# A change to a kernel

A Trainium2 kernel in Tile for eight cores. Each change is traced through the code before it is run; then its result is given, and at the end why.

## The inputs

From the reference program:

~~~python
D_MODEL = 1024
BATCH = 1
SEQ = 512
DEPTH = 2
F32 = jnp.float32
N_MIXERS = 4
N_META = 16
EXPAND = 2
D_INNER = EXPAND * D_MODEL
RMS_EPS = 1e-6
LN_EPS = 1e-5
ROPE_THETA = 10000.0
Q_BLOCK = 128
HY_SHORT = 3
HY_EMB = 33
HY_BANDS = (HY_EMB - 1) // 2
HY_HIDDEN = 64
HY_SHORT_DECAY_PCT = 0.3
HY_LONG_DECAY_PCT = 1.5
HY_DECAY_TARGET = 1e-2
HY_FILTER_EPS = 1e-6
DA_HEAD_DIM = 64
DA_V_DIM = 2 * DA_HEAD_DIM
DA_HEADS = D_INNER // DA_V_DIM
DA_QK = DA_HEADS * 2 * DA_HEAD_DIM
DA_NORM_EPS = 1e-5
GDN_HEAD_DIM = 128
GDN_V_HEADS = D_INNER // GDN_HEAD_DIM
GDN_K_HEADS = GDN_V_HEADS // 2
GDN_QK = GDN_K_HEADS * GDN_HEAD_DIM
GDN_SHORT = 3
GDN_CHUNK = 64
CF_WIDTH = 31
N_A = (DEPTH + 3) // N_MIXERS
N_B = (DEPTH + 2) // N_MIXERS
N_C = (DEPTH + 1) // N_MIXERS
N_D = DEPTH // N_MIXERS
kernel_name = "hybrid_bidir_interleaved_encoder"
~~~

The reference program's inputs, by name, type and shape, before any split over the cores:

~~~text
x: bfloat16 [1, 512, 1024]
meta: bfloat16 [16, 1024]
norm_pre: bfloat16 [2, 1024]
norm_post: bfloat16 [2, 1024]
hy_w_in: bfloat16 [1, 1024, 8192]
hy_b_in: bfloat16 [1, 8192]
hy_conv_w: bfloat16 [1, 3, 6144]
hy_conv_b: bfloat16 [1, 6144]
hy_f_w1: bfloat16 [1, 33, 64]
hy_f_b1: bfloat16 [1, 64]
hy_f_w2: bfloat16 [1, 64, 64]
hy_f_b2: bfloat16 [1, 64]
hy_f_w3: bfloat16 [1, 64, 64]
hy_f_b3: bfloat16 [1, 64]
hy_f_w4: bfloat16 [1, 64, 4096]
hy_f_freq: bfloat16 [1, 64]
hy_skip: bfloat16 [1, 2048]
hy_w_out: bfloat16 [1, 2048, 1024]
da_w_in: bfloat16 [1, 1024, 8192]
da_lambda: bfloat16 [1, 4, 64]
da_subln: bfloat16 [1, 128]
da_w_out: bfloat16 [1, 2048, 1024]
gdn_w_in: bfloat16 [0, 1024, 6208]
gdn_conv_w: bfloat16 [0, 3, 4096]
gdn_a_log: bfloat16 [0, 2, 16]
gdn_dt_bias: bfloat16 [0, 2, 16]
gdn_o_norm: bfloat16 [0, 128]
gdn_w_out: bfloat16 [0, 2048, 1024]
cf_w_in: bfloat16 [0, 1024, 6144]
cf_b_in: bfloat16 [0, 6144]
cf_dw_w: bfloat16 [0, 31, 2048]
cf_dw_b: bfloat16 [0, 2048]
cf_ln_g: bfloat16 [0, 2048]
cf_ln_b: bfloat16 [0, 2048]
cf_w_out: bfloat16 [0, 2048, 1024]
cf_b_out: bfloat16 [0, 1024]
~~~

## The kernel

This version passes the check below.

~~~python
import contextlib
import math
import numpy as np
import ml_dtypes
from concourse import mybir
import concourse.bass as bass
AF = mybir.ActivationFunctionType
OP = mybir.AluOpType
AX = mybir.AxisListType
BF = mybir.dt.bfloat16
F32 = mybir.dt.float32
GROUPS = [list(range(8))]
T = 528
NM = 16
NX = 512
NFFT = 2 * T
NF = T + 1
D = 1024
CH = 256
LAM_INIT = 0.8 - 0.6 * math.exp(-0.3)
MAGIC = 12582912.0
def input_shard_spec():
    return {
        "hy_w_out": (None, ("core_a", "core_b", "hbm"), None),
        "da_w_out": (None, ("core_a", "core_b", "hbm"), None),
    }
def _tables():
    bf = ml_dtypes.bfloat16
    idx = np.arange(NF, dtype=np.int64)
    ang = 2.0 * np.pi * ((idx[:, None] * idx[None, :]) % NFFT) / NFFT
    cs = np.stack([np.cos(ang), np.sin(ang)], axis=1)
    main = np.ascontiguousarray(cs[:512, :, :T].reshape(4, 128, 2, T).transpose(1, 0, 2, 3)).astype(bf)
    ktail = np.ascontiguousarray(cs[512:T, :, :512]).astype(bf)
    ftail = np.ascontiguousarray(cs[512:, :, :T].transpose(1, 0, 2).reshape(34, T)).astype(bf)
    fcol = np.zeros((640, 2, 17))
    fcol[:T] = cs[:T, :, 512:]
    fcol = np.ascontiguousarray(fcol.reshape(5, 128, 34).transpose(1, 0, 2)).astype(bf)
    tl = np.linspace(0.0, 1.0, T, dtype=np.float32)[:, None].astype(np.float64)
    w = 2.0 * math.pi * np.arange(T)[:, None] / T
    bands = np.linspace(1e-4, 15.0, 16, dtype=np.float32)[None, :].astype(np.float64)
    z = np.concatenate([tl, np.cos(bands * w), -np.sin(bands * w)], axis=1).T
    z2 = np.zeros((97, 272), np.float32)
    z2[0:33] = np.concatenate([z[:, 0:256], z[:, 512:528]], axis=1)
    z2[64:97] = np.concatenate([z[:, 256:512], z[:, 512:528]], axis=1)
    mx = math.log(1e-2) / 0.3
    mn = math.log(1e-2) / 1.5
    deltas = np.abs(np.linspace(mn, mx, 2048, dtype=np.float32)).astype(np.float64)
    dec = np.zeros((640, 2048))
    dec[:T] = np.exp(-tl * deltas[None, :])
    dec = np.ascontiguousarray(dec.reshape(5, 128, 8, 256).transpose(2, 1, 0, 3)).astype(bf)
    wrow = np.full(17, 2.0 / NFFT)
    wrow[16] = 1.0 / NFFT
    pc = np.full((128, 4), 2.0 / NFFT, np.float32)
    pc[0, 0] = 1.0 / NFFT
    order = np.concatenate([np.concatenate([16 + r * 64 + np.arange(64), 2 * r + np.arange(2)]) for r in range(8)])
    inv = 10000.0 ** (-np.arange(0, 64, 2, dtype=np.float64) / 64)
    a = order[None, :] * inv[:, None]
    c, s = np.cos(a), np.sin(a)
    cosk = np.concatenate([c, c, c, c], axis=0)
    sink = np.concatenate([-s, s, -s, s], axis=0)
    xcols = np.concatenate([r * 66 + b * 16 + np.arange(16) for b in range(4) for r in range(8)])
    cosq, sinq = cosk[:, xcols] * 0.125, sink[:, xcols] * 0.125
    rope = np.concatenate([cosk, sink, cosq, sinq], axis=1).astype(bf)
    ident = np.eye(128)
    perm = np.zeros((128, 128))
    for p in range(128):
        perm[p ^ 32, p] = 1.0
    pi = np.arange(128)
    fold = (pi[:, None] % 32 == pi[None, :] % 32).astype(np.float32)
    sel = np.zeros((128, 2, 32))
    for p in range(128):
        for b in range(2):
            sel[p, b, b * 16 + p % 16] = 1.0
    mats = np.concatenate([ident, perm, np.ones((128, 128)), sel.reshape(128, 64)], axis=1).astype(bf)
    cf = np.zeros((128, 4 + 34 + 128 + 272), np.float32)
    cf[:, 0:4] = pc
    cf[:, 4:38] = np.concatenate([wrow, wrow])[None, :]
    cf[:, 38:166] = fold
    cf[:97, 166:] = z2
    return main, ktail, ftail, fcol, dec, cf, rope, mats
def kernel(tc, ins, outs):
    nc = tc.nc
    V, A, P, PE, SP = nc.vector, nc.scalar, nc.gpsimd, nc.tensor, nc.sync
    out = outs[0]
    ins = {k: v[tuple(slice(None) for _ in v.shape)] for k, v in ins.items()}
    main_np, ktail_np, ftail_np, fcol_np, dec_np, cf_np, rope_np, mats_np = _tables()
    d_main = nc.inline_tensor(main_np, name="c_dft")
    d_ktail = nc.inline_tensor(ktail_np, name="c_dftk")
    d_ftail = nc.inline_tensor(ftail_np, name="c_dftf")
    d_fcol = nc.inline_tensor(fcol_np, name="c_dftc")
    d_dec = nc.inline_tensor(dec_np, name="c_dec")
    d_cf = nc.inline_tensor(cf_np, name="c_cf")
    d_rope = nc.inline_tensor(rope_np, name="c_rope")
    d_mats = nc.inline_tensor(mats_np, name="c_mats")
    phase = {"pre": None, "acts": []}
    def nosync(frm, to, why):
        tc.add_manual_dep(frm, to.name, mybir.DependencyInfo(mybir.DependencyClass.NoSync, mybir.DependencyReason.SCHED_ONLY), reason=why)
    def table(name):
        pre = A.preload_act_table_set(name).ins
        if phase["pre"] is not None:
            nosync(pre, phase["pre"], "table order")
        for i in phase["acts"]:
            nosync(pre, i, "table order")
        phase["pre"], phase["acts"] = pre, []
    def tact(*args, **kw):
        i = A.activation(*args, **kw).ins
        nosync(i, phase["pre"], "table order")
        phase["acts"].append(i)
        return i
    spid = SP.partition_id()
    ppid = P.partition_id()
    stack = contextlib.ExitStack()
    pstk = contextlib.ExitStack()
    with tc.sbuf_pool(name="cst", bufs=1) as cst:
        pools = {}
        def psum_split(nm, nsm, tagp):
            pstk.close()
            pools["mm"] = pstk.enter_context(tc.psum_pool(name="mm" + tagp, bufs=nm))
            pools["sm"] = pstk.enter_context(tc.psum_pool(name="sm" + tagp, bufs=nsm))
        psum_split(3, 2, "a")
        def mm_tile(shape, dt=F32):
            return pools["mm"].tile(shape, dt, name="mmt", tag="mmt")
        def sm_tile(shape, dt=F32):
            return pools["sm"].tile(shape, dt, name="smt", tag="smt")
        hp = stack.enter_context(tc.sbuf_pool(name="hy", bufs=1))
        x = ins["x"]
        table("natural_log_exp_and_others")
        xt = hp.tile([128, 4, D], BF, name="xt")
        xm = hp.tile([NM, D], BF, name="xm")
        mats = cst.tile([128, 448], BF, name="mats")
        cf = cst.tile([128, 438], F32, name="cf")
        w1l = hp.tile([33, 64], BF, name="w1l")
        w23l = hp.tile([64, 2, 64], BF, name="w23l")
        w1f = hp.tile([97, 128], F32, name="w1f")
        w23f = hp.tile([128, 2, 128], F32, name="w23f")
        w4 = hp.tile([128, 2, 2, CH], BF, name="w4")
        prn = hp.tile([16, 128], BF, name="prn")
        prm = hp.tile([4, 128], BF, name="prm")
        prow = hp.tile([17, 256], BF, name="prow")
        prl = hp.tile([17, 128], BF, name="prl")
        dec = hp.tile([128, 5, CH], BF, name="dec")
        ktab = hp.tile([128, 2, 512], BF, name="ktab")
        itab = hp.tile([128, T], BF, name="itab")
        V.memset(w1f[:], 0.0)
        V.memset(w23f[:], 0.0)
        V.memset(w4[:], 0.0)
        V.memset(ktab[:], 0.0)
        V.memset(itab[:], 0.0)
        R_B1, R_FR = 0, 3
        R_BIN, R_CW, R_CB, R_SK = 0, 4, 13, 16
        SP.dma_start(out=xm[:], in_=ins["meta"])
        for a in range(4):
            SP.dma_start(out=xt[:, a, :], in_=x[0, a * 128:(a + 1) * 128, :])
        A.dma_start(out=prn[:], in_=ins["norm_pre"].rearrange("l (k p) -> (l k) p", p=128))
        A.dma_start(out=mats[:], in_=d_mats[:])
        P.dma_start(out=w1l[:], in_=ins["hy_f_w1"][0])
        P.dma_start(out=w23l[:, 0, :], in_=ins["hy_f_w2"][0])
        P.dma_start(out=w23l[:, 1, :], in_=ins["hy_f_w3"][0])
        for r, nme in ((0, "hy_f_b1"), (1, "hy_f_b2"), (2, "hy_f_b3"), (3, "hy_f_freq")):
            P.dma_start(out=prm[r:r + 1, :].rearrange("r (h k) -> r h k", h=2), in_=ins[nme].unsqueeze(1).broadcast_to([1, 2, 64]))
        psl = bass.ds(ppid * CH, CH)
        P.dma_start(out=prow[R_BIN:R_BIN + 4, :], in_=ins["hy_b_in"].rearrange("o (s c) -> (o s) c", s=4)[:, psl])
        P.dma_start(out=prow[R_CW:R_CW + 9, :], in_=ins["hy_conv_w"][0].rearrange("j (s c) -> (j s) c", s=3)[:, psl])
        P.dma_start(out=prow[R_CB:R_CB + 3, :], in_=ins["hy_conv_b"].rearrange("o (s c) -> (o s) c", s=3)[:, psl])
        P.dma_start(out=prow[R_SK:R_SK + 1, :], in_=ins["hy_skip"][:, psl])
        P.dma_start(out=cf[:], in_=d_cf[:])
        pc = cf[:, 0:4]
        wrow = cf[:, 4:38]
        fold = cf[:, 38:166]
        z2 = cf[0:97, 166:438]
        win = hp.tile([128, 4, 8, CH], BF, name="win")
        tab = hp.tile([128, 4, 2, T], BF, name="tab")
        fcol = hp.tile([128, 5, 34], BF, name="fcol")
        ssl = bass.ds(spid * CH, CH)
        wsrc = ins["hy_w_in"][0].rearrange("(k p) (s c) -> s p k c", p=128, s=4)
        def load_win(s):
            for hk in range(2):
                SP.dma_start(out=win[:, s, 4 * hk:4 * hk + 4, :], in_=wsrc[s, :, 4 * hk:4 * hk + 4, ssl])
        load_win(2)
        load_win(1)
        for h in range(2):
            SP.dma_start(out=w4[64 * h:64 * h + 64, h, :, :],
                         in_=ins["hy_f_w4"][0].rearrange("k (d c) -> k d c", d=2)[:, :, ssl])
        SP.dma_start(out=dec[:], in_=d_dec[bass.ds(spid, 1)].rearrange("o p k c -> (o p) k c"))
        load_win(0)
        SP.dma_start(out=fcol[:], in_=d_fcol[:])
        SP.dma_start(out=ktab[0:16], in_=d_ktail[:])
        for k in range(4):
            SP.dma_start(out=tab[:, k, :, :], in_=d_main[:, k, :, :])
        SP.dma_start(out=itab[0:34, :], in_=d_ftail[:])
        load_win(3)
        SP.dma_start(out=prl[0:16, :], in_=ins["norm_post"].rearrange("l (k p) -> (l k) p", p=128))
        SP.dma_start(out=prl[16:17, :], in_=ins["da_subln"])
        hown = cst.tile([66, D], BF, name="hown")
        SP.dma_start(out=hown[0:64, :], in_=x[0, bass.ds(spid * 64, 64), :])
        SP.dma_start(out=hown[64:66, :], in_=ins["meta"][bass.ds(spid * 2, 2), :])
        wout = cst.tile([128, 2, D], BF, name="wout")
        SP.dma_start(out=wout[:], in_=ins["hy_w_out"][0].rearrange("(k p) n -> p k n", p=128))
        dwin = cst.tile([128, 4, 8, CH], BF, name="dwin")
        dsrc = ins["da_w_in"][0].rearrange("(k p) (s c) -> s p k c", p=128, s=4)
        for s in range(4):
            for hk in range(2):
                SP.dma_start(out=dwin[:, s, 4 * hk:4 * hk + 4, :], in_=dsrc[s, :, 4 * hk:4 * hk + 4, ssl])
        rope = cst.tile([128, 2080], BF, name="rope")
        SP.dma_start(out=rope[:], in_=d_rope[:])
        dwout = cst.tile([128, 2, D], BF, name="dwout")
        SP.dma_start(out=dwout[:], in_=ins["da_w_out"][0].rearrange("(k p) n -> p k n", p=128))
        lamb = cst.tile([128, 4, 64], BF, name="lamb")
        SP.dma_start(out=lamb[:], in_=ins["da_lambda"].rearrange("o a b -> o (a b)").broadcast_to([128, 256]).rearrange("p (a b) -> p a b", a=4))
        gpf = cst.tile([128, 256], BF, name="gpf")
        for g in range(4):
            SP.dma_start(out=gpf[32 * g:32 * g + 32, :], in_=ins["norm_post"][1:2, 256 * g:256 * g + 256].broadcast_to([32, 256]))
        ident = mats[:, 0:128]
        perm = mats[:, 128:256]
        ones = mats[:, 256:384]
        sel = mats[:, 384:448].rearrange("p (b t) -> p b t", b=2)
        def columns(rows, n, nm):
            prp = sm_tile([128, n], BF)
            PE.transpose(prp[:], rows, ident[:n, :n])
            c_ = cst.tile([128, n], F32, name=nm)
            V.tensor_copy(out=c_[:], in_=prp[:])
            return c_
        gpre = columns(prn[:], 16, "gpre")
        eps6 = cst.tile([128, 1], F32, name="eps6")
        V.memset(eps6[:], 1e-6)
        gfull = hp.tile([128, 8, 128], BF, name="gfull")
        V.tensor_copy(out=gfull[:], in_=gpre[:, 0:8].unsqueeze(2).broadcast_to([128, 8, 128]))
        yT = hp.tile([128, 8, T], BF, name="yT")
        sst = hp.tile([128, 5], F32, name="sst")
        rst = hp.tile([128, 5], F32, name="rst")
        V.memset(sst[:], 1.0)
        junk = hp.tile([128, D], BF, name="junk")
        junk2 = hp.tile([128, D], BF, name="junk2")
        xn = hp.tile([128, 5, D], BF, name="xn")
        parm = None
        for grp in ((0, 1, 2), (3, 4)):
            for a in grp:
                n = NM if a == 0 else 128
                src = xm[:] if a == 0 else xt[:, a - 1, :]
                if a in (0, 1, 4):
                    A.activation(junk[:n], src, AF.Square, accum_out=sst[:n, a:a + 1])
                else:
                    V.scalar_tensor_tensor(junk2[:n], src, 1.0, src, OP.mult, OP.mult, accum_out=sst[:n, a:a + 1])
            gs = slice(grp[0], grp[-1] + 1)
            tact(rst[:, gs], sst[:, gs], AF.Ln, bias=eps6[:], scale=1.0 / D)
            tact(rst[:, gs], rst[:, gs], AF.Exp, scale=-0.5)
            for a in grp:
                n = NM if a == 0 else 128
                src = xm[:] if a == 0 else xt[:, a - 1, :]
                if a in (2, 4):
                    A.activation(xn[:n, a, :], src, AF.Copy, scale=rst[:n, a:a + 1])
                else:
                    V.tensor_scalar(xn[:n, a, :], src, rst[:n, a:a + 1], None, OP.mult)
                ps = sm_tile([128, 8, 128], BF)
                for k in range(8):
                    PE.transpose(ps[:, k, 0:n], xn[:n, a, k * 128:(k + 1) * 128], ident[:n, :n])
                c0 = 0 if a == 0 else NM + (a - 1) * 128
                V.tensor_tensor(yT[:, :, c0:c0 + n], ps[:, :, 0:n], gfull[:, :, 0:n], OP.mult)
        parm = columns(prm[:], 4, "parm")
        def col(r, h):
            return par[h][:, r:r + 1]
        table("silu_and_others")
        for h in range(2):
            V.tensor_copy(out=w1f[64 * h:64 * h + 33, 64 * h:64 * h + 64], in_=w1l[:])
            V.tensor_copy(out=w23f[64 * h:64 * h + 64, :, 64 * h:64 * h + 64], in_=w23l[:])
        fsc = hp.tile([128, 4], F32, name="fsc")
        V.tensor_scalar_mul(fsc[:, 3:4], parm[:, R_FR:R_FR + 1], 1.0 / (2.0 * math.pi))
        for i in range(3):
            V.tensor_tensor(fsc[:, i:i + 1], fsc[:, 3:4], parm[:, R_B1 + i:R_B1 + i + 1], OP.mult)
        hd_prev = None
        hdn3 = hp.tile([128, 272], BF, name="hdn3")
        for i in range(3):
            ps = sm_tile([128, 272])
            if i == 0:
                PE.matmul(ps[:], lhsT=w1f[:], rhs=z2, start=True, stop=True)
            else:
                PE.matmul(ps[:], lhsT=w23f[:, i - 1, :], rhs=hd_prev[:], start=True, stop=True)
            a_ = hp.tile([128, 272], F32, name=f"fa{i}")
            k_ = hp.tile([128, 272], F32, name=f"fk{i}")
            V.tensor_scalar(a_[:], ps[:], fsc[:, 3:4], fsc[:, i:i + 1], OP.mult, OP.add)
            V.tensor_scalar(k_[:], a_[:], MAGIC, MAGIC, OP.add, OP.subtract)
            V.tensor_tensor(a_[:], a_[:], k_[:], OP.subtract)
            if i < 2:
                hd_prev = hp.tile([128, 272], F32, name=f"fh{i}")
                tact(hd_prev[:], a_[:], AF.Sin, scale=2.0 * math.pi * (1.0 - 2.0 ** -21))
            else:
                tact(hdn3[:], a_[:], AF.Sin, scale=2.0 * math.pi * (1.0 - 2.0 ** -21))
        par = [columns(prow[:, 128 * h:128 * h + 128], 17, f"par{h}") for h in range(2)]
        filt = hp.tile([128, 5, 2, CH], BF, name="filt")
        fab = hp.tile([128, 5, 2, CH], BF, name="fab")
        hsd = hp.tile([128, 5, 2, CH], BF, name="hsd")
        hcol = [(0, 0), (0, 128), (1, 0), (1, 128), (0, 256)]
        P.memset(fab[:, 4], 0.0)
        P.memset(hsd[:, 4], 0.0)
        for k in range(5):
            n = 128 if k < 4 else NM
            h, c0 = hcol[k]
            ps = sm_tile([128, 2, CH])
            PE.matmul(ps[:n].rearrange("p a b -> p (a b)"), lhsT=hdn3[:, c0:c0 + n],
                      rhs=w4[:, h].rearrange("p a b -> p (a b)"), start=True, stop=True)
            V.tensor_tensor(filt[:n, k], ps[:n], dec[:n, k, :].unsqueeze(1).broadcast_to([n, 2, CH]), OP.mult)
            A.activation(fab[:n, k], filt[:n, k], AF.Abs)
            if k == 0:
                V.memset(filt[0:1, 0, 1, :], 0.0)
            V.tensor_tensor(hsd[:n, k, 0], filt[:n, k, 0], filt[:n, k, 1], OP.add)
            V.tensor_tensor(hsd[:n, k, 1], filt[:n, k, 0], filt[:n, k, 1], OP.subtract)
        rn = hp.tile([128, 2], F32, name="rn")
        def filt_norm():
            ps = sm_tile([128, 2])
            for h in range(2):
                i = 0
                for k in range(5):
                    for d in range(2):
                        PE.matmul(ps[:, h:h + 1], lhsT=fab[:, k, d, h * 128:(h + 1) * 128], rhs=ones[:, 0:1],
                                  start=(i == 0), stop=(i == 9))
                        i += 1
            V.tensor_scalar_add(rn[:], ps[:], 1e-6)
            V.reciprocal(rn[:], rn[:])
        def tabf(k, c, f):
            return tab[:, k, c, f * 128:f * 128 + 128] if k < 4 else ktab[:, c, f * 128:f * 128 + 128]
        def proj(w, s, h, dst):
            for hf in range(2):
                for k in range(8):
                    PE.matmul(dst[:, hf, 0:264], lhsT=w[:, s, k, h * 128:(h + 1) * 128],
                              rhs=yT[:, k, hf * 264:(hf + 1) * 264], start=(k == 0), stop=(k == 7))
        ub = {}
        st = {}
        def stream(s, h, eng):
            ps = mm_tile([128, 2, 512])
            proj(win, s, h, ps)
            u = hp.tile([128, 530], BF, name=f"u{s}{h}")
            P.memset(u[:, 0:1], 0.0)
            P.memset(u[:, 529:530], 0.0)
            A.activation(u[:, 1:529].rearrange("p (a b) -> p a b", a=2), ps[:, :, 0:264], AF.Identity,
                         bias=col(R_BIN + s, h))
            c = hp.tile([128, T], BF, name=f"c{s}{h}")
            w = [col(R_CW + 3 * j + s, h) for j in range(3)]
            if eng is V:
                V.tensor_scalar(c[:], u[:, 1:529], w[1], col(R_CB + s, h), OP.mult, OP.add)
                V.scalar_tensor_tensor(c[:], u[:, 0:528], w[0], c[:], OP.mult, OP.add)
                V.scalar_tensor_tensor(c[:], u[:, 2:530], w[2], c[:], OP.mult, OP.add)
            else:
                e0 = hp.tile([128, T], BF, name=f"e0{h}")
                e2 = hp.tile([128, T], BF, name=f"e2{h}")
                A.activation(c[:], u[:, 1:529], AF.Identity, bias=col(R_CB + s, h), scale=w[1])
                A.activation(e0[:], u[:, 0:528], AF.Copy, scale=w[0])
                A.activation(e2[:], u[:, 2:530], AF.Copy, scale=w[2])
                P.tensor_tensor(e0[:], e0[:], e2[:], OP.add)
                P.tensor_tensor(c[:], c[:], e0[:], OP.add)
            st[s, h] = c
        vx = [None, None]
        vxs = [None, None]
        vxT = hp.tile([128, 5, CH], BF, name="vxT")
        vps = None
        for h in range(2):
            stream(2, h, V)
            stream(1, h, V)
            v_ = hp.tile([128, T], BF, name=f"vx{h}")
            V.tensor_tensor(v_[:], st[2, h][:], st[1, h][:], OP.mult)
            vx[h] = v_
            s_ = hp.tile([128, T], BF, name=f"vxs{h}")
            V.tensor_scalar(s_[:], v_[:], col(R_SK, h), None, OP.mult)
            vxs[h] = s_
        filt_norm()
        P.memset(vxT[:, 4, :], 0.0)
        Hs = hp.tile([128, 4, 2, CH], BF, name="Hs")
        for f in range(4):
            ps = sm_tile([128, 2, CH])
            for c in range(2):
                for k in range(5):
                    PE.matmul(ps[:, c, :], lhsT=tabf(k, c, f), rhs=hsd[:, k, c, :], start=(k == 0), stop=(k == 4))
            A.activation(Hs[:, f], ps[:], AF.Copy, scale=pc[:, f:f + 1])
        psh_ = sm_tile([128, 2, 34])
        for h in range(2):
            for c in range(2):
                for k in range(5):
                    PE.matmul(psh_[:, h, 17 * c:17 * c + 17], lhsT=hsd[:, k, c, h * 128:(h + 1) * 128],
                              rhs=fcol[:, k, 17 * c:17 * c + 17], start=(k == 0), stop=(k == 4))
        Ht = hp.tile([128, 2, 34], F32, name="Ht")
        V.tensor_tensor(Ht[:], psh_[:], wrow.unsqueeze(1).broadcast_to([128, 2, 34]), OP.mult)
        for k in range(5):
            n = 128 if k < 4 else NM
            ps = sm_tile([128, CH], BF)
            for h in range(2):
                PE.transpose(ps[:n, h * 128:(h + 1) * 128], vx[h][:, k * 128:k * 128 + n], ident)
            V.tensor_copy(out=vxT[:n, k, :], in_=ps[:n])
        psv_ = sm_tile([128, 2, 34])
        for h in range(2):
            for k in range(5):
                PE.matmul(psv_[:, h, :], lhsT=vxT[:, k, h * 128:(h + 1) * 128], rhs=fcol[:, k, :],
                          start=(k == 0), stop=(k == 4))
        Vt = hp.tile([128, 2, 34], F32, name="Vt")
        A.activation(Vt[:], psv_[:], AF.Copy)
        ya = hp.tile([128, 2, 2, 17], F32, name="ya")
        yb = hp.tile([128, 2, 2, 17], F32, name="yb")
        Yt = hp.tile([128, 2, 34], BF, name="Yt")
        Vt4 = Vt[:].rearrange("p h (c f) -> p h c f", c=2)
        V.tensor_tensor(ya[:], Vt4, Ht[:, :, 0:17].unsqueeze(2).broadcast_to([128, 2, 2, 17]), OP.mult)
        V.tensor_tensor(yb[:], Vt4, Ht[:, :, 17:34].unsqueeze(2).broadcast_to([128, 2, 2, 17]), OP.mult)
        V.tensor_tensor(Yt[:, :, 0:17], ya[:, :, 0], yb[:, :, 1], OP.subtract)
        V.tensor_tensor(Yt[:, :, 17:34], ya[:, :, 1], yb[:, :, 0], OP.add)
        Y = hp.tile([128, 4, 2, CH], BF, name="Y")
        for f in range(4):
            ps = sm_tile([128, 2, CH])
            for c in range(2):
                for k in range(5):
                    PE.matmul(ps[:, c, :], lhsT=tabf(k, c, f), rhs=vxT[:, k, :], start=(k == 0), stop=(k == 4))
            vs = hp.tile([128, 2, CH], BF, name=f"vs{f}")
            phase["acts"].append(A.activation(vs[:], ps[:], AF.Copy).ins)
            pa = hp.tile([128, 2, CH], BF, name=f"pa{f}")
            pb = hp.tile([128, 2, CH], BF, name=f"pb{f}")
            V.tensor_tensor(pa[:], vs[:], Hs[:, f, 0, :].unsqueeze(1).broadcast_to([128, 2, CH]), OP.mult)
            V.tensor_tensor(pb[:], vs[:], Hs[:, f, 1, :].unsqueeze(1).broadcast_to([128, 2, CH]), OP.mult)
            V.tensor_tensor(Y[:, f, 0], pa[:, 0], pb[:, 1], OP.subtract)
            V.tensor_tensor(Y[:, f, 1], pa[:, 1], pb[:, 0], OP.add)
        Yf = hp.tile([128, CH], BF, name="Yf")
        P.memset(Yf[:], 0.0)
        psy = sm_tile([128, CH], BF)
        for h in range(2):
            PE.transpose(psy[:34, h * 128:(h + 1) * 128], Yt[:, h, :], ident)
        V.tensor_copy(out=Yf[:34, :], in_=psy[:34, :])
        parl = columns(prl[:], 17, "parl")
        hT = cst.tile([128, 8, 66], BF, name="hT")
        pshT = sm_tile([128, 8, 66], BF)
        for k in range(8):
            PE.transpose(pshT[:, k, :], hown[:, k * 128:(k + 1) * 128], ident[:66, :66])
        V.tensor_copy(out=hT[:], in_=pshT[:])
        g1 = cst.tile([128, 8, 66], BF, name="g1")
        P.tensor_copy(out=g1[:], in_=parl[:, 0:8].unsqueeze(2).broadcast_to([128, 8, 66]))
        g2 = cst.tile([128, 8, 66], BF, name="g2")
        P.tensor_copy(out=g2[:], in_=gpre[:, 8:16].unsqueeze(2).broadcast_to([128, 8, 66]))
        hsq = cst.tile([128, 8, 66], BF, name="hsq")
        A.activation(hsq[:], hT[:], AF.Square)
        psv = sm_tile([128, 66])
        for k in range(8):
            PE.matmul(psv[:], lhsT=ones, rhs=hsq[:, k, :], start=(k == 0), stop=(k == 7))
        shh = cst.tile([128, 66], F32, name="shh")
        V.tensor_scalar(shh[:], psv[:], 1.0 / D, 1e-6, OP.mult, OP.add)
        onesd = cst.tile([128, 128], BF, name="onesd")
        V.tensor_scalar_mul(onesd[:], ones, 1.0 / D)
        hT2 = cst.tile([128, 8, 66], BF, name="hT2")
        V.tensor_scalar_mul(hT2[:], hT[:], 2.0)
        hg2 = cst.tile([128, 8, 66], BF, name="hg2")
        V.tensor_tensor(hg2[:], hT[:], g2[:], OP.mult)
        gate = [None, None]
        for h in range(2):
            stream(0, h, P)
            ps = mm_tile([128, 2, 512])
            proj(win, 3, h, ps)
            sz = hp.tile([128, T], BF, name=f"sz{h}")
            tact(sz[:].rearrange("p (a b) -> p a b", a=2), ps[:, :, 0:264], AF.Silu, bias=col(R_BIN + 3, h))
            g_ = hp.tile([128, T], BF, name=f"g{h}")
            V.tensor_tensor(g_[:], sz[:], st[0, h][:], OP.mult)
            gate[h] = g_
        yg = cst.tile([128, 2, 8, 66], BF, name="yg")
        cvs = [hp.tile([128, T], BF, name=f"cv{h}") for h in range(2)]
        for hf, (c0, c1) in enumerate(((0, 272), (272, T))):
            n = c1 - c0
            ps = mm_tile([128, 2, 512])
            for h in range(2):
                i = 0
                for f in range(4):
                    for c in range(2):
                        PE.matmul(ps[:, h, 0:n], lhsT=Y[:, f, c, h * 128:(h + 1) * 128],
                                  rhs=tab[:, f, c, c0:c1], start=(i == 0), stop=False)
                        i += 1
                PE.matmul(ps[:, h, 0:n], lhsT=Yf[:, h * 128:(h + 1) * 128], rhs=itab[:, c0:c1], start=False, stop=True)
                cv = cvs[h]
                V.scalar_tensor_tensor(cv[:, c0:c1], ps[:, h, 0:n], rn[:, h:h + 1], vxs[h][:, c0:c1], OP.mult, OP.add)
                x0 = NM if hf == 0 else c0
                V.tensor_tensor(yg[:, h, 4 * hf:4 * hf + 4, 0:64], cv[:, x0:c1].rearrange("p (r t) -> p r t", r=4),
                                gate[h][:, x0:c1].rearrange("p (r t) -> p r t", r=4), OP.mult)
                if hf == 0:
                    V.tensor_tensor(yg[:, h, :, 64:66], cv[:, 0:NM].rearrange("p (r t) -> p r t", r=8),
                                    gate[h][:, 0:NM].rearrange("p (r t) -> p r t", r=8), OP.mult)
        stack.close()
        dp = stack.enter_context(tc.sbuf_pool(name="da", bufs=1, reuse_waits="tile"))
        table("natural_log_exp_and_others")
        av = dp.tile([128, 8, 66], BF, name="av")
        prd = dp.tile([128, 3, 8, 66], BF, name="prd")
        ag2 = dp.tile([128, 8, 66], BF, name="ag2")
        NP = 4
        JP = 8 // NP
        pouts = [dp.tile([128, 8, JP, 66], BF, name=f"po{q}") for q in range(NP)]
        rins = [dp.tile([128, 8, JP * 66], BF, name=f"ri{q}") for q in range(NP)]
        for j in range(8):
            q, jj = j // JP, j % JP
            ps = mm_tile([128, 2, 512])
            for hf in range(2):
                for h in range(2):
                    PE.matmul(ps[:, hf, 0:264], lhsT=wout[:, h, j * 128:(j + 1) * 128],
                              rhs=yg[:, h, 4 * hf:4 * hf + 4, :], start=(h == 0), stop=(h == 1))
            src = ps[:, :, 0:264].rearrange("p a (r t) -> p a r t", r=4)
            dst = pouts[q][:, :, jj, :].rearrange("p (a r) t -> p a r t", a=2)
            if jj % 2 == 0:
                A.activation(dst, src, AF.Copy)
            else:
                V.tensor_copy(out=dst, in_=src)
        with tc.collective(replica_groups=GROUPS, shared_outs=[r[:] for r in rins], sems=NP) as cc:
            incs = [cc.remote_dma_broadcast_einops(rins[q][:], pouts[q][:].rearrange("p s j t -> p s (j t)"),
                                                   remote_sem=cc.sems[q], rearrange="R p S f -> S p R f") for q in range(NP)]
            for q in range(NP):
                cc.wait_inc(cc.sems[q], incs[q], acquire=[rins[q][:]])
        pst = sm_tile([128, 3, 66])
        for q in range(NP):
            jq = slice(JP * q, JP * q + JP)
            n = JP * 66
            ps = mm_tile([128, 2, 512])
            yv = ps[:, 0, 0:n].rearrange("p (j t) -> p j t", j=JP)
            for r in range(8):
                PE.matmul(ps[:, 0, 0:n], lhsT=ident, rhs=rins[q][:, r, :], start=(r == 0), stop=(r == 7))
            V.tensor_tensor(av[:, jq], yv, g1[:, jq], OP.mult)
            A.activation(prd[:, 0, jq], yv, AF.Square)
            V.tensor_tensor(prd[:, 1, jq], av[:, jq], hT2[:, jq], OP.mult)
            A.activation(prd[:, 2, jq], av[:, jq], AF.Square)
            V.tensor_tensor(ag2[:, jq], av[:, jq], g2[:, jq], OP.mult)
            for j in range(JP * q, JP * q + JP):
                PE.matmul(pst[:], lhsT=onesd[:], rhs=prd[:, :, j, :], start=(j == 0), stop=(j == 7))
        rs1 = dp.tile([128, 66], F32, name="rs1")
        rs1b = dp.tile([128, 66], BF, name="rs1b")
        rs2 = dp.tile([128, 66], BF, name="rs2")
        t1 = dp.tile([128, 66], F32, name="mt1")
        h1b = dp.tile([128, 8, 66], BF, name="h1b")
        wg = dp.tile([128, 8, 66], BF, name="wg")
        y2 = dp.tile([128, 8, 66], BF, name="y2")
        tact(rs1[:], pst[:, 0, :], AF.Ln, bias=eps6[:])
        tact(rs1[:], rs1[:], AF.Exp, scale=-0.5)
        V.tensor_copy(out=rs1b[:], in_=rs1[:])
        V.tensor_tensor(t1[:], rs1[:], pst[:, 2, :], OP.mult)
        V.tensor_tensor(wg[:, 0:4], ag2[:, 0:4], rs1b[:].unsqueeze(1).broadcast_to([128, 4, 66]), OP.mult)
        V.tensor_tensor(t1[:], pst[:, 1, :], t1[:], OP.add)
        V.tensor_tensor(wg[:, 4:8], ag2[:, 4:8], rs1b[:].unsqueeze(1).broadcast_to([128, 4, 66]), OP.mult)
        V.tensor_tensor(t1[:], t1[:], rs1[:], OP.mult)
        V.tensor_tensor(wg[:, 0:4], wg[:, 0:4], hg2[:, 0:4], OP.add)
        V.tensor_tensor(t1[:], t1[:], shh[:], OP.add)
        V.tensor_tensor(wg[:, 4:8], wg[:, 4:8], hg2[:, 4:8], OP.add)
        tact(rs2[:], t1[:], AF.Ln)
        tact(rs2[:], rs2[:], AF.Exp, scale=-0.5)
        for q in range(2):
            jq = slice(4 * q, 4 * q + 4)
            lst = V.tensor_tensor(y2[:, jq], wg[:, jq], rs2[:].unsqueeze(1).broadcast_to([128, 4, 66]), OP.mult)
        with tc.issue_after(lst.ins):
            V.tensor_tensor(h1b[:], av[:], rs1b[:].unsqueeze(1).broadcast_to([128, 8, 66]), OP.mult)
            V.tensor_tensor(h1b[:], h1b[:], hT[:], OP.add)
        evs = [dp.tile([128, 8, 4, 66], BF, name=f"ev{q}") for q in range(2)]
        with tc.collective(replica_groups=GROUPS, shared_outs=[evs[0][:], evs[1][:]], sems=2) as cc:
            incs = [cc.remote_dma_broadcast_einops(evs[q][:].rearrange("p r k t -> p r (k t)"),
                                                   y2[:, 4 * q:4 * q + 4].rearrange("p k t -> p (k t)"),
                                                   remote_sem=cc.sems[q], repeat="R p f -> S p R f") for q in range(2)]
            for q in range(2):
                cc.wait_inc(cc.sems[q], incs[q], acquire=[evs[q][:]])
        psh = sm_tile([128, 2, 256], BF)
        for u in range(2):
            for k in range(8):
                g = k // 2
                PE.transpose(psh[32 * g:32 * g + 32, u, (k % 2) * 128:(k % 2) * 128 + 128], h1b[:, k, 32 * u:32 * u + 32], ident)
        h1t = dp.tile([128, 2, 256], BF, name="h1t")
        V.tensor_copy(out=h1t[:], in_=psh[:])
        lt = cst.tile([128, 2, 64], F32, name="lt")
        V.tensor_tensor(lt[:], lamb[:].rearrange("p (a b) d -> p a b d", b=2)[:, :, 0, :],
                        lamb[:].rearrange("p (a b) d -> p a b d", b=2)[:, :, 1, :], OP.mult)
        l2 = cst.tile([128, 2], F32, name="l2")
        V.tensor_reduce(l2[:], lt[:], AX.X, OP.add)
        tact(l2[:], l2[:], AF.Exp)
        nlam = cst.tile([128, 1], F32, name="nlam")
        V.tensor_tensor(nlam[:], l2[:, 1:2], l2[:, 0:1], OP.subtract)
        V.tensor_scalar_add(nlam[:], nlam[:], -LAM_INIT)
        slv = cst.tile([128, 1], F32, name="slv")
        V.tensor_scalar_mul(slv[:], parl[:, 16:17], 1.0 - LAM_INIT)
        psum_split(2, 4, "b")
        qT = dp.tile([128, 2, NX], BF, name="qT")
        kT = dp.tile([128, 2, T], BF, name="kT")
        vN = dp.tile([128, 2, 5, 128], BF, name="vN")
        szq = dp.tile([128, 2, NX], BF, name="szq")
        def projx(s, h, dst):
            for k in range(8):
                PE.matmul(dst, lhsT=dwin[:, s, k, h * 128:(h + 1) * 128], rhs=evs[k // 4][:, :, k % 4, 0:64],
                          start=(k == 0), stop=(k == 7))
        def proja(s, h, raw):
            for hf in range(2):
                ps = sm_tile([128, 264])
                for k in range(8):
                    PE.matmul(ps[:], lhsT=dwin[:, s, k, h * 128:(h + 1) * 128],
                              rhs=evs[k // 4][:, 4 * hf:4 * hf + 4, k % 4, :], start=(k == 0), stop=(k == 7))
                A.activation(raw[:, hf * 264:hf * 264 + 264], ps[:], AF.Copy)
        def rope_apply(raw, n, cos, sin, dst, nm, eng):
            t1 = dp.tile([128, n], BF, name="t1" + nm)
            t2 = dp.tile([128, n], BF, name="t2" + nm)
            eng.tensor_tensor(t1[:], raw[:], cos, OP.mult)
            pieces = 2 if n > 512 else 1
            w = n // pieces
            for i in range(pieces):
                sl = slice(i * w, i * w + w)
                ps = sm_tile([128, w])
                PE.matmul(ps[:], lhsT=perm, rhs=raw[:, sl], start=True, stop=True)
                V.tensor_tensor(t2[:, sl], ps[:], sin[:, sl], OP.mult)
            V.tensor_tensor(dst, t1[:], t2[:], OP.add)
        def perm_view(ap):
            return ap.rearrange("p (b r t) -> p r b t", b=4, r=8)
        def nat_view(ap):
            return ap.rearrange("p (r b t) -> p r b t", b=4, r=8)
        def do_k(h):
            raw = dp.tile([128, T], BF, name=f"kr{h}")
            proja(1, h, raw)
            rope_apply(raw, T, rope[:, 0:528], rope[:, 528:1056], kT[:, h, :], f"k{h}", V if h == 0 else P)
        def do_q(h):
            ps = sm_tile([128, 512])
            projx(0, h, ps[:])
            raw = dp.tile([128, NX], BF, name=f"qr{h}")
            A.activation(perm_view(raw[:]), nat_view(ps[:]), AF.Copy)
            rope_apply(raw, NX, rope[:, 1056:1568], rope[:, 1568:2080], qT[:, h, :], f"q{h}", V if h == 0 else P)
        def do_z(h):
            ps = sm_tile([128, 512])
            projx(3, h, ps[:])
            zc = dp.tile([128, NX], BF, name=f"zc{h}")
            zs = dp.tile([128, NX], BF, name=f"zs{h}")
            sf = dp.tile([128, NX], F32, name=f"sf{h}")
            sg = dp.tile([128, NX], BF, name=f"sg{h}")
            V.tensor_scalar(perm_view(zc[:]), nat_view(ps[:]), -80.0, None, OP.max)
            P.tensor_scalar(zs[:], zc[:], slv[:], None, OP.mult)
            tact(sf[:], zc[:], AF.Exp, scale=-1.0)
            tact(sf[:], sf[:], AF.Ln, bias=1.0)
            tact(sg[:], sf[:], AF.Exp, scale=-1.0)
            V.tensor_tensor(szq[:, h, :], sg[:], zs[:], OP.mult)
        def do_v(h):
            raw = dp.tile([128, T], BF, name=f"vr{h}")
            proja(2, h, raw)
            pv = sm_tile([128, 5, 128], BF)
            for k in range(5):
                n = 128 if k < 4 else NM
                PE.transpose(pv[:n, k, :], raw[:, k * 128:k * 128 + n], ident)
            V.tensor_copy(out=vN[:, h, 0:4, :], in_=pv[:, 0:4, :])
            V.tensor_copy(out=vN[:NM, h, 4, :], in_=pv[:NM, 4, :])
        oT = dp.tile([128, 2, NX], BF, name="oT")
        P.memset(vN[:, :, 4, :], 0.0)
        att = stack.enter_context(tc.sbuf_pool(name="att", bufs=3))
        units = {}
        cbs = [dp.tile([128, 640], BF, name=f"cb{i}") for i in range(4)]
        for cb_ in cbs:
            P.memset(cb_[:, T:640], 0.0)
        qst = {}
        def scores(qi, h):
            if h == 0:
                qst[qi] = (att.tile([128, 2, 2], F32, name="sums"), att.tile([128, 2, 2], F32, name="nm"))
            sm_, nm_ = qst[qi]
            pr = [None, None]
            scs = [mm_tile([128, 1024]) for _ in range(2)]
            for lo, hi in ((0, 512), (512, 528)):
                for m in range(2):
                    PE.matmul(scs[m][:, lo:hi], lhsT=qT[64 * m:64 * m + 64, h, qi * 128:(qi + 1) * 128],
                              rhs=kT[64 * m:64 * m + 64, h, lo:hi], start=True, stop=True)
            for m in range(2):
                V.tensor_reduce(nm_[:, h, m:m + 1], scs[m][:, 0:T], AX.X, OP.max, negate=True)
                pr[m] = att.tile([128, T], BF, name=f"pr{m}")
                tact(pr[m][:], scs[m][:, 0:T], AF.Exp, bias=nm_[:, h, m:m + 1], accum_out=sm_[:, h, m:m + 1])
            cc_ = att.tile([128, 1], F32, name="cc")
            V.reciprocal(cc_[:], sm_[:, h, 1:2])
            V.scalar_tensor_tensor(cc_[:], cc_[:], nlam[:], sm_[:, h, 0:1], OP.mult, OP.mult)
            cb = cbs[(2 * qi + h) % 4]
            if h == 1 and qi < 3:
                P.tensor_scalar(pr[1][:], pr[1][:], cc_[:], None, OP.mult)
                P.tensor_tensor(cb[:, 0:T], pr[1][:], pr[0][:], OP.add)
            else:
                V.scalar_tensor_tensor(cb[:, 0:T], pr[1][:], cc_[:], pr[0][:], OP.mult, OP.add)
            units[qi, h] = cb
        def stage_t(qi, h):
            cb = units[qi, h]
            pt = sm_tile([128, 5, 128], BF)
            for k in range(5):
                PE.transpose(pt[:, k, :], cb[:, k * 128:k * 128 + 128], ident)
            pts = att.tile([128, 5, 128], BF, name=f"pts{h}")
            V.tensor_copy(out=pts[:], in_=pt[:])
            units[qi, h] = pts
        def stage_o(qi):
            sm_, nm_ = qst[qi]
            po = sm_tile([128, 2, 128])
            ss = att.tile([128, 2], F32, name="ss")
            e_ = att.tile([128, 2], F32, name="e_")
            V.tensor_tensor(e_[:], sm_[:, :, 0], sm_[:, :, 0], OP.mult)
            jk = att.tile([128, 2, 128], BF, name="jk")
            for h in range(2):
                pts = units[qi, h]
                for k in range(5):
                    PE.matmul(po[:, h, :], lhsT=pts[:, k, :], rhs=vN[:, h, k, :], start=(k == 0), stop=(k == 4))
                A.activation(jk[:, h, :], po[:, h, :], AF.Square, scale=128.0 ** -0.5, accum_out=ss[:, h:h + 1])
            V.scalar_tensor_tensor(e_[:], e_[:], 1e-5, ss[:], OP.mult, OP.add)
            tact(e_[:], e_[:], AF.Ln)
            tact(e_[:], e_[:], AF.Exp, scale=-0.5)
            on = att.tile([128, 2, 128], BF, name="on")
            pot = sm_tile([128, 2, 128], BF)
            for h in range(2):
                if qi < 3 or h == 0:
                    A.activation(on[:, h, :], po[:, h, :], AF.Copy, scale=e_[:, h:h + 1])
                else:
                    V.tensor_scalar(on[:, h, :], po[:, h, :], e_[:, h:h + 1], None, OP.mult)
                PE.transpose(pot[:, h, :], on[:, h, :], ident)
            V.tensor_tensor(oT[:, :, qi * 128:(qi + 1) * 128], pot[:], szq[:, :, qi * 128:(qi + 1) * 128], OP.mult)
        fos = [dp.tile([128, 2, D], BF, name=f"fo{u}") for u in range(2)]
        fis = [dp.tile([128, 2, D], BF, name=f"fi{u}") for u in range(2)]
        def outproj(qi):
            u, b = qi // 2, qi % 2
            for dh in range(2):
                ps = sm_tile([128, 512])
                for h in range(2):
                    PE.matmul(ps[:], lhsT=oT[:, h, qi * 128:(qi + 1) * 128],
                              rhs=dwout[:, h, dh * 512:(dh + 1) * 512], start=(h == 0), stop=(h == 1))
                if dh == 0 or qi < 3:
                    A.activation(fos[u][:, b, dh * 512:dh * 512 + 512], ps[:], AF.Copy)
                else:
                    V.tensor_copy(out=fos[u][:, b, 512:1024], in_=ps[:])
        def exchange(u):
            fi = fis[u]
            with tc.collective(replica_groups=GROUPS, shared_outs=[fi[:]], sems=1) as cc:
                (recv,) = cc.sems
                inc = cc.remote_dma_broadcast_einops(fi[:].rearrange("p b d -> p (b d)"), fos[u][:].rearrange("p b d -> p (b d)"),
                                                     remote_sem=recv, rearrange="R (S t) f -> S (R t) f")
                cc.wait_inc(recv, inc, acquire=[fi[:]])
        def finish(u):
            fi = fis[u]
            ps = sm_tile([128, 256])
            for g in range(4):
                for b in range(2):
                    PE.matmul(ps[32 * g:32 * g + 32, :], lhsT=sel[:, b, :], rhs=fi[:, b, g * 256:(g + 1) * 256],
                              start=(b == 0), stop=(b == 1), tile_position=(0, 32 * g), skip_group_check=True)
            fss = dp.tile([128, 1], F32, name=f"fss{u}")
            fjk = dp.tile([128, 256], BF, name=f"fjk{u}")
            A.activation(fjk[:], ps[:], AF.Square, accum_out=fss[:])
            yfg = dp.tile([128, 256], F32, name=f"yfg{u}")
            V.tensor_tensor(yfg[:], ps[:], gpf[:], OP.mult)
            psf = sm_tile([128, 1])
            PE.matmul(psf[:], lhsT=fold, rhs=fss[:], start=True, stop=True)
            fr = dp.tile([128, 1], F32, name=f"fr{u}")
            tact(fr[:], psf[:], AF.Ln, bias=eps6[:], scale=1.0 / D)
            tact(fr[:], fr[:], AF.Exp, scale=-0.5)
            fin = dp.tile([128, 256], BF, name=f"fin{u}")
            V.scalar_tensor_tensor(fin[:], yfg[:], fr[:], h1t[:, u, :], OP.mult, OP.add)
            fa = dp.tile([128, 8, 256], BF, name=f"fa{u}")
            with tc.collective(replica_groups=GROUPS, shared_outs=[fa[:]], sems=1) as cc:
                (recv,) = cc.sems
                inc = cc.remote_dma_broadcast_einops(fa[:], fin[:], remote_sem=recv, repeat="R p f -> S p R f")
                cc.wait_inc(recv, inc, acquire=[fa[:]])
            for g in range(4):
                (SP if g % 2 == 0 else A).dma_start(
                    out=out[0].rearrange("(r u t) d -> u t r d", r=8, u=2)[u, :, :, 256 * g:256 * g + 256],
                    in_=fa[32 * g:32 * g + 32])
        do_k(0)
        do_q(0)
        do_k(1)
        scores(0, 0)
        do_q(1)
        scores(1, 0)
        do_v(0)
        scores(0, 1)
        do_v(1)
        scores(1, 1)
        do_z(0)
        stage_t(0, 0)
        do_z(1)
        stage_t(0, 1)
        scores(2, 0)
        stage_o(0)
        stage_t(1, 0)
        scores(2, 1)
        outproj(0)
        stage_t(1, 1)
        scores(3, 0)
        stage_o(1)
        stage_t(2, 0)
        scores(3, 1)
        outproj(1)
        exchange(0)
        stage_t(2, 1)
        stage_o(2)
        stage_t(3, 0)
        outproj(2)
        stage_t(3, 1)
        stage_o(3)
        outproj(3)
        finish(0)
        exchange(1)
        finish(1)
        pstk.close()
        stack.close()
~~~

## The check

Each version is built for the chip and then run in the instruction-level simulator with its race detector on. The run must end, and the outputs must be finite and agree with the reference within bounds. A version can fail by a data race, a semaphore race, a deadlock, NaN or inf, wrong values, a read of memory that it has not written, or a refusal by the build. The simulator fills memory that was never written with NaN and refuses most reads of bytes that still belong to an earlier tile. Tile gives a tile its slot at its first write; tiles of one tag take their slots in the order in which the code first writes them, while other ready work may be reordered; a deadlock over slots is found when the kernel is built. The race detector takes semaphore waits and drains, with what follows from them, as order. Queue order serves between TensorE's matmuls and transposes, except in the row-tile case below; on another engine it does not order a compute instruction's write after an earlier compute instruction's read, whatever the distance. It also counts as data races, when nothing orders them, two engines on one PSUM bank and 32-partition quadrant, reads included; two matmuls from different row tiles of one tiling mode into one bank and quadrant; and two Pool instructions in which different Q7 cores both read or both write the same 16 partitions, the cores being counted from each operand's start partition. A wait on an engine's compute instruction covers its earlier compute instructions. Most reads of SBUF or PSUM bytes last written under another tensor's name are refused, padding included.

## Change 1, to the kernel above

~~~diff
--- before.py
+++ after.py
@@ -115,7 +115,8 @@
         pools = {}
         def psum_split(nm, nsm, tagp):
             pstk.close()
-            pools["mm"] = pstk.enter_context(tc.psum_pool(name="mm" + tagp, bufs=nm))
+            if nm:
+                pools["mm"] = pstk.enter_context(tc.psum_pool(name="mm" + tagp, bufs=nm))
             pools["sm"] = pstk.enter_context(tc.psum_pool(name="sm" + tagp, bufs=nsm))
         psum_split(3, 2, "a")
         def mm_tile(shape, dt=F32):
@@ -567,7 +568,10 @@
         V.tensor_scalar_add(nlam[:], nlam[:], -LAM_INIT)
         slv = cst.tile([128, 1], F32, name="slv")
         V.tensor_scalar_mul(slv[:], parl[:, 16:17], 1.0 - LAM_INIT)
-        psum_split(2, 4, "b")
+        psum_split(0, 3, "b")
+        scp = pstk.enter_context(tc.psum_pool(name="scp", bufs=1))
+        sca = scp.tile([128, 2560], F32, name="sca")
+        slot = [0]
         qT = dp.tile([128, 2, NX], BF, name="qT")
         kT = dp.tile([128, 2, T], BF, name="kT")
         vN = dp.tile([128, 2, 5, 128], BF, name="vN")
@@ -644,15 +648,22 @@
                 qst[qi] = (att.tile([128, 2, 2], F32, name="sums"), att.tile([128, 2, 2], F32, name="nm"))
             sm_, nm_ = qst[qi]
             pr = [None, None]
-            scs = [mm_tile([128, 1024]) for _ in range(2)]
-            for lo, hi in ((0, 512), (512, 528)):
+            offs = []
+            for m in range(2):
+                offs.append(T * (slot[0] % 4))
+                slot[0] += 1
+            for part in range(2):
                 for m in range(2):
-                    PE.matmul(scs[m][:, lo:hi], lhsT=qT[64 * m:64 * m + 64, h, qi * 128:(qi + 1) * 128],
-                              rhs=kT[64 * m:64 * m + 64, h, lo:hi], start=True, stop=True)
+                    o = offs[m]
+                    cutc = (o // 512 + 1) * 512
+                    lo, hi = (o, cutc) if part == 0 else (cutc, o + T)
+                    PE.matmul(sca[:, lo:hi], lhsT=qT[64 * m:64 * m + 64, h, qi * 128:(qi + 1) * 128],
+                              rhs=kT[64 * m:64 * m + 64, h, lo - o:hi - o], start=True, stop=True)
             for m in range(2):
-                V.tensor_reduce(nm_[:, h, m:m + 1], scs[m][:, 0:T], AX.X, OP.max, negate=True)
+                sc = sca[:, offs[m]:offs[m] + T]
+                V.tensor_reduce(nm_[:, h, m:m + 1], sc, AX.X, OP.max, negate=True)
                 pr[m] = att.tile([128, T], BF, name=f"pr{m}")
-                tact(pr[m][:], scs[m][:, 0:T], AF.Exp, bias=nm_[:, h, m:m + 1], accum_out=sm_[:, h, m:m + 1])
+                tact(pr[m][:], sc, AF.Exp, bias=nm_[:, h, m:m + 1], accum_out=sm_[:, h, m:m + 1])
             cc_ = att.tile([128, 1], F32, name="cc")
             V.reciprocal(cc_[:], sm_[:, h, 1:2])
             V.scalar_tensor_tensor(cc_[:], cc_[:], nlam[:], sm_[:, h, 0:1], OP.mult, OP.mult)
@@ -708,14 +719,14 @@
                     A.activation(fos[u][:, b, dh * 512:dh * 512 + 512], ps[:], AF.Copy)
                 else:
                     V.tensor_copy(out=fos[u][:, b, 512:1024], in_=ps[:])
-        def exchange(u):
-            fi = fis[u]
-            with tc.collective(replica_groups=GROUPS, shared_outs=[fi[:]], sems=1) as cc:
-                (recv,) = cc.sems
-                inc = cc.remote_dma_broadcast_einops(fi[:].rearrange("p b d -> p (b d)"), fos[u][:].rearrange("p b d -> p (b d)"),
-                                                     remote_sem=recv, rearrange="R (S t) f -> S (R t) f")
-                cc.wait_inc(recv, inc, acquire=[fi[:]])
-        def finish(u):
+        fas = [dp.tile([128, 8, 256], BF, name=f"fa{u}") for u in range(2)]
+        fins = [dp.tile([128, 256], BF, name=f"fin{u}") for u in range(2)]
+        def a2a(cc, u, sem):
+            return cc.remote_dma_broadcast_einops(fis[u][:].rearrange("p b d -> p (b d)"), fos[u][:].rearrange("p b d -> p (b d)"),
+                                                  remote_sem=sem, rearrange="R (S t) f -> S (R t) f")
+        def gath(cc, u, sem):
+            return cc.remote_dma_broadcast_einops(fas[u][:], fins[u][:], remote_sem=sem, repeat="R p f -> S p R f")
+        def reduce(u):
             fi = fis[u]
             ps = sm_tile([128, 256])
             for g in range(4):
@@ -732,17 +743,12 @@
             fr = dp.tile([128, 1], F32, name=f"fr{u}")
             tact(fr[:], psf[:], AF.Ln, bias=eps6[:], scale=1.0 / D)
             tact(fr[:], fr[:], AF.Exp, scale=-0.5)
-            fin = dp.tile([128, 256], BF, name=f"fin{u}")
-            V.scalar_tensor_tensor(fin[:], yfg[:], fr[:], h1t[:, u, :], OP.mult, OP.add)
-            fa = dp.tile([128, 8, 256], BF, name=f"fa{u}")
-            with tc.collective(replica_groups=GROUPS, shared_outs=[fa[:]], sems=1) as cc:
-                (recv,) = cc.sems
-                inc = cc.remote_dma_broadcast_einops(fa[:], fin[:], remote_sem=recv, repeat="R p f -> S p R f")
-                cc.wait_inc(recv, inc, acquire=[fa[:]])
+            V.scalar_tensor_tensor(fins[u][:], yfg[:], fr[:], h1t[:, u, :], OP.mult, OP.add)
+        def store(u):
             for g in range(4):
                 (SP if g % 2 == 0 else A).dma_start(
                     out=out[0].rearrange("(r u t) d -> u t r d", r=8, u=2)[u, :, :, 256 * g:256 * g + 256],
-                    in_=fa[32 * g:32 * g + 32])
+                    in_=fas[u][32 * g:32 * g + 32])
         do_k(0)
         do_q(0)
         do_k(1)
@@ -752,32 +758,41 @@
         do_v(0)
         scores(0, 1)
         do_v(1)
+        stage_t(0, 0)
         scores(1, 1)
         do_z(0)
-        stage_t(0, 0)
+        stage_t(0, 1)
         do_z(1)
-        stage_t(0, 1)
         scores(2, 0)
+        stage_t(1, 0)
         stage_o(0)
-        stage_t(1, 0)
         scores(2, 1)
-        outproj(0)
         stage_t(1, 1)
         scores(3, 0)
         stage_o(1)
         stage_t(2, 0)
         scores(3, 1)
+        outproj(0)
+        stage_t(2, 1)
+        stage_t(3, 0)
+        stage_o(2)
         outproj(1)
-        exchange(0)
-        stage_t(2, 1)
-        stage_o(2)
-        stage_t(3, 0)
-        outproj(2)
+        with tc.collective(replica_groups=GROUPS, shared_outs=[fis[0][:]], sems=1) as cc:
+            cc.wait_inc(cc.sems[0], a2a(cc, 0, cc.sems[0]), acquire=[fis[0][:]])
         stage_t(3, 1)
         stage_o(3)
+        outproj(2)
+        reduce(0)
         outproj(3)
-        finish(0)
-        exchange(1)
-        finish(1)
+        with tc.collective(replica_groups=GROUPS, shared_outs=[fis[1][:], fas[0][:]], sems=2) as cc:
+            inc0 = a2a(cc, 1, cc.sems[0])
+            inc1 = gath(cc, 0, cc.sems[1])
+            cc.wait_inc(cc.sems[0], inc0, acquire=[fis[1][:]])
+            cc.wait_inc(cc.sems[1], inc1, acquire=[fas[0][:]])
+        reduce(1)
+        store(0)
+        with tc.collective(replica_groups=GROUPS, shared_outs=[fas[1][:]], sems=1) as cc:
+            cc.wait_inc(cc.sems[0], gath(cc, 1, cc.sems[0]), acquire=[fas[1][:]])
+        store(1)
         pstk.close()
         stack.close()
~~~

### Trace

1. The diff, hunk by hunk.
- `psum_split` creates the "mm" pool only if `nm` is non-zero.
- `psum_split(0, 3, "b")` leaves "sm" with 3 slots. A new pool "scp" holds one tile `sca` [128, 2560] F32, and `slot` is a counter.
- `scores` drops its two `mm_tile([128, 1024])` tiles for windows of `sca` at `T * (slot[0] % 4)`. Each window is cut at a bank edge, and the reduce and Exp read `sc`.
- `exchange` and `finish` are split into `a2a`, `gath`, `reduce` and `store`. `fas` and `fins` become lists allocated up front.
- The call order changes: some `stage_t` calls come earlier and `outproj` calls later. The second collective carries `a2a` of half 1 and `gath` of half 0 on two semaphores.

2. PSUM space. `sca` is 2560 * 4 = 10240 bytes per partition, which is 5 banks of 2048. The "sm" pool has 3 slots of one bank, since its largest tile is [128, 512] F32 = 2048 bytes and [128, 5, 128] BF = 1280 bytes. Together that is 8 banks. The old pools are closed first by `pstk.close()`. It fits exactly.

3. Does anything still call `mm_tile` after the split? The remaining users are `stream`, the gate projection, the inverse transform, the output projection and the reduction after the first collective, all before `psum_split(0, 3, "b")`. Only `scores` used it afterwards, and that call is gone.

4. The windows. The offsets are 0, 528, 1056 and 1584, and the bank edges lie at 512, 1024, 1536 and 2048.
- Slot 0 covers 0..528: bank 0, and 16 columns of bank 1.
- Slot 1 covers 528..1056: bank 1 from column 528, and 32 columns of bank 2.
- Slot 2 covers 1056..1584: bank 2 from 1056, and 48 columns of bank 3.
- Slot 3 covers 1584..2112: bank 3 from 1584, and 64 columns of bank 4.

For o = 0, `cutc` = (0 + 1) * 512 = 512. For 528 it is 1024, for 1056 it is 1536, and for 1584 it is 2048. No single matmul crosses a bank, the widest is 512 columns, and `kT` is indexed 0..528 in full. Shapes are legal and every column of each window is written before it is read.

5. Does `start=True` on a shared bank damage a neighbour? Each output column range is written by one matmul with `start=True, stop=True`, so nothing accumulates. Clearing the written bits leaves the data. The values alone would be right.

6. Which row tiles write which bank? The operands are `qT[64 * m:64 * m + 64, ...]` and `kT[64 * m:64 * m + 64, ...]`. K = 64 starts at partition 0 for m = 0 and at partition 64 for m = 1, so the two m belong to different row tiles of the 64-row mode. Both write all 128 output partitions, hence all four quadrants.

First call, `scores(0, 0)`, slots 0 and 1, in emitted order:
- part 0, m=0: columns 0..512, bank 0, row tile 0.
- part 0, m=1: columns 528..1024, bank 1, row tile 64.
- part 1, m=0: columns 512..528, bank 1, row tile 0.
- part 1, m=1: columns 1024..1056, bank 2, row tile 64.

The second and third are neighbours on the TensorE queue. They go to one bank and the same quadrants from different row tiles.

7. Could something order those two? The third matmul reads `qT` and `kT`, both ready before the first of the four, and no other engine touches bank 1 between them within this call. The Trainium skill's PSUM page says that different row tiles may not access one bank at the same time, that the hardware does not arbitrate, and that software must synchronise them. It measured a collision error or silently wrong sums. Tile serializes same-bank pairs of two different engines. For two TensorE instructions it relies on queue order, and that does not serve across row tiles. No semaphore, drain or manual dependency stands in `scores` between the two parts. The pair is unordered on any schedule, since only queue order stands between the two and they come from different row tiles. Disjoint columns (512..528 against 528..1024) do not help, because the rule goes by bank and quadrant.

8. A middle trip. `scores(1, 0)` takes slots 2 and 3: part 0, m=1 writes 1584..2048 in bank 3 from row tile 64, and part 1, m=0 writes 1536..1584 in bank 3 from row tile 0. It is the same conflict. Calls alternate between the two pairs, so the last call, `scores(3, 1)`, is the eighth. It starts at slot counter 14, with offsets 1056 and 1584, and conflicts in bank 3 once more. The removed code gave each m its own tile of two banks, so its 16-column tails fell in separate banks.

9. Banks shared between the reading engines. `V.tensor_reduce` for m=1 reads banks 1 and 2, while the Exp for m=0 reads banks 0 and 1. These are two engines on one bank within one tensor, and Tile's bank-level tracking serializes exactly that pair. It costs time and makes no race.

10. Slots and order. For `cbs`, (2,0) reuses index 0 after `stage_t(0, 0)`, (2,1) reuses 1 after `stage_t(0, 1)`, (3,0) reuses 2 after `stage_t(1, 0)`, and (3,1) reuses 3 after `stage_t(1, 1)`. `pts0` of qi=3 needs the slot of qi=0, which `stage_o(0)` has already released. `sums` of qi=3 likewise follows `stage_o(0)`. In "sm", `stage_o` holds `po` and `pot`, two of three slots. No cycle shows.

11. Collectives. `fis[0]` is acquired before `reduce(0)`. `fins[0]` is written in `reduce(0)` before `gath(cc, 0, ...)`, and `fos[1]` is complete after `outproj(3)`. In the two-semaphore block each transfer has its own semaphore and its own `wait_inc`. `store(0)` reads `fas[0]` after its acquire. `outproj(0)` and `outproj(1)` both precede the first `a2a`, and `stage_o(0)` and `stage_o(1)` precede them. No further fault appears.

12. Weighing. Space, shapes, values, slots and semaphores close. What stays open is steps 6 to 8: adjacent matmuls of row tiles 0 and 64 into bank 1 (later bank 3) with no wait between. It is present from the first `scores` call on every schedule. The forecast is that the race detector reports a data race between two PE writes to `sca`.

Verdict before the run: it fails with a data race (chance of passing: 4 in 100).

### Result

The version failed with a data race.

~~~text
concourse.bass_interp.WorkerRaceCondition: Worker process crashed during simulation: 1 (exit code 1), 2 (exit code 1), 3 (exit code 1), 4 (exit code 1), 5 (exit code 1), 6 (exit code 1), 7 (exit code 1), 8 (exit code 1)
Worker 1 raised bass_rust.PsumBankConflict: PSUM bank conflict (core 0): PE WRITE(sca_1090) and the earlier PE WRITE(sca_1090) both use PSUM bank 4, partitions 0-31, and nothing orders them: the earlier instruction is PE instruction #1015 and engine PE is only synchronized with PE instructions through #1009. PSUM collision: two Tensor Engine matmuls from different row tiles (stationary operands at SBUF partitions 64 and 0, tiling mode 64x128) write the same PSUM bank quadrant (partitions 0-127 and 0-127) without ordering. The PE array runs different row tiles of one tiling mode concurrently; o [cut]
Prior Instruction I-1199 :  PE Matmult out=[dt.float32@sca_1090_set+528:[[2560, 128], [1, 496]]] in=[dt.bfloat16@kT_1092_set+67584:[[1056, 64], [1, 496]], dt.bfloat16@qT_1091_set+65536:[[1024, 64], [1, 128]]] start_tensor_calc=True stop_tensor_calc=True tile_size=(64, 128) tile_position=(64, 0) ldweights=False  update:S[PE_88]+=2 layer=timed_kernel
Current Instruction I-1200 :  PE Matmult out=[dt.float32@sca_1090_set+512:[[2560, 128], [1, 16]]] in=[dt.bfloat16@kT_1092_set+512:[[1056, 64], [1, 16]], dt.bfloat16@qT_1091_set:[[1024, 64], [1, 128]]] start_tensor_calc=True stop_tensor_calc=True tile_size=(64, 128) tile_position=(0, 0) ldweights=False  layer=timed_kernel
Prior Instruction Traceback:
File "kernel.py", line 755, in kernel
scores(0, 0)
File "kernel.py", line 660, in scores
PE.matmul(sca[:, lo:hi], lhsT=qT[64 * m:64 * m + 64, h, qi * 128:(qi + 1) * 128],
~~~

## Trying a fix

Step 6 found it. I-1199 writes `sca` from column 528 at tile (64, 0), I-1200 columns 512 to 527 at (0, 0), both in PSUM bank 4, instructions unordered. Zero-padded K=128 operands put both on one row tile, where queue order serves, and keep the windows.

~~~diff
--- before.py
+++ after.py
@@ -574,5 +574,7 @@
         slot = [0]
         qT = dp.tile([128, 2, NX], BF, name="qT")
-        kT = dp.tile([128, 2, T], BF, name="kT")
+        kT = dp.tile([128, 2, 2, T], BF, name="kT")
+        V.memset(kT[64:128, 0], 0.0)
+        V.memset(kT[0:64, 1], 0.0)
         vN = dp.tile([128, 2, 5, 128], BF, name="vN")
         szq = dp.tile([128, 2, NX], BF, name="szq")
@@ -599,5 +601,6 @@
                 PE.matmul(ps[:], lhsT=perm, rhs=raw[:, sl], start=True, stop=True)
                 V.tensor_tensor(t2[:, sl], ps[:], sin[:, sl], OP.mult)
-            V.tensor_tensor(dst, t1[:], t2[:], OP.add)
+            for p0, p1, d_ in dst:
+                V.tensor_tensor(d_, t1[p0:p1, :], t2[p0:p1, :], OP.add)
         def perm_view(ap):
             return ap.rearrange("p (b r t) -> p r b t", b=4, r=8)
@@ -607,5 +610,6 @@
             raw = dp.tile([128, T], BF, name=f"kr{h}")
             proja(1, h, raw)
-            rope_apply(raw, T, rope[:, 0:528], rope[:, 528:1056], kT[:, h, :], f"k{h}", V if h == 0 else P)
+            halves = [(64 * m, 64 * m + 64, kT[64 * m:64 * m + 64, m, h, :]) for m in range(2)]
+            rope_apply(raw, T, rope[:, 0:528], rope[:, 528:1056], halves, f"k{h}", V if h == 0 else P)
         def do_q(h):
             ps = sm_tile([128, 512])
@@ -613,5 +617,5 @@
             raw = dp.tile([128, NX], BF, name=f"qr{h}")
             A.activation(perm_view(raw[:]), nat_view(ps[:]), AF.Copy)
-            rope_apply(raw, NX, rope[:, 1056:1568], rope[:, 1568:2080], qT[:, h, :], f"q{h}", V if h == 0 else P)
+            rope_apply(raw, NX, rope[:, 1056:1568], rope[:, 1568:2080], [(0, 128, qT[:, h, :])], f"q{h}", V if h == 0 else P)
         def do_z(h):
             ps = sm_tile([128, 512])
@@ -658,6 +662,6 @@
                     cutc = (o // 512 + 1) * 512
                     lo, hi = (o, cutc) if part == 0 else (cutc, o + T)
-                    PE.matmul(sca[:, lo:hi], lhsT=qT[64 * m:64 * m + 64, h, qi * 128:(qi + 1) * 128],
-                              rhs=kT[64 * m:64 * m + 64, h, lo - o:hi - o], start=True, stop=True)
+                    PE.matmul(sca[:, lo:hi], lhsT=qT[:, h, qi * 128:(qi + 1) * 128],
+                              rhs=kT[:, m, h, lo - o:hi - o], start=True, stop=True)
             for m in range(2):
                 sc = sca[:, offs[m]:offs[m] + T]
~~~

Every score matmul now contracts 128 partitions on one row tile, so queue order covers the shared banks within a call and across calls. The half of `kT` that belongs to the other m is zero and `qT` is finite, so each sum is unchanged. `kT` grows by 2112 bytes per partition; PSUM stays at eight banks. What remains is a fault hidden behind the first, in the new collectives or slots, though the counts found no cycle. Chance of passing: 84 in 100.

The patched version passed the check.

The run confirms that with every score matmul on one row tile the shared banks raise no conflict, and that `kT` at twice its size still fits; the patched version was not run on a chip. It cures the fault and keeps the four windows in five banks and the new collectives. It gives up the m=0 and m=1 matmuls running concurrently on two row tiles. By the same rule, padding `qT` per m instead would also put both on one row tile; that was not run.

## Why change 1 failed

The deciding rule is in the Trainium skill's PSUM page: matmuls from different row tiles of one tiling mode must not write one bank and quadrant unordered. Before the change one two-bank `mm_tile([128, 1024])` per m kept them apart.

The skill page measured error 1004 at four or more fp32 columns per matmul, and both matmuls of the reported pair are wider, so the fault is one that a chip can meet; this kernel was not run on a chip.

The trace in hindsight. The forecast before the first run was right. Steps 6 and 7 decided it, by listing the four matmuls in issue order with their columns and row tiles. Step 8 recounts correctly: eight calls, the last starting at counter 14 with offsets 1056 and 1584. The steps do not compare the row tiles in bank 2 of `sca`, which slot 1 (m=1) and slot 2 (m=0) share across calls; the patch puts those matmuls on one row tile too.

The failing run got as far as simulation, so the space sum of step 2 (five banks plus three) and the absence of a slot deadlock in step 10 are settled. The patched version keeps the offsets, the call order and the collectives. Its pass settles for the simulator that the pair of step 9 makes no race, since the two windows of a call still share a bank between Vector and Scalar, and step 11. No second fault showed.

To carry over. When matmul outputs come to share a PSUM bank, as windows packed at offsets that are not whole banks do, list for each bank and 32-partition quadrant the row tile of every matmul writing it, and look for two different row tiles of one tiling mode with nothing but queue order between them, even at disjoint columns.
